# A change to a kernel

A Trainium2 kernel in raw Bass. Each change is traced through the code before it is run; then its result is given, and at the end why.

## The inputs

From the reference program:

~~~python
D_MODEL = 1024
BATCH = 1
SEQ = 512
DEPTH = 1
SSM_HEADS = 16
SSM_HEAD_DIM = 64
SSM_WIDTH = SSM_HEADS * SSM_HEAD_DIM
SSM_GROUPS = 2
SSM_STATE = 128
CONV_WIDTH = 4
CHUNK = 128
CONV_DIM = SSM_WIDTH + 2 * SSM_GROUPS * SSM_STATE
ATT_HEADS = 16
ATT_HEAD_DIM = 64
ATT_WIDTH = ATT_HEADS * ATT_HEAD_DIM
Q_BLOCK = 128
MIX_WIDTH = SSM_WIDTH + ATT_WIDTH
D_FF = 4 * D_MODEL
SPLITS = [SSM_WIDTH,
          SSM_WIDTH + CONV_DIM,
          SSM_WIDTH + CONV_DIM + SSM_HEADS,
          SSM_WIDTH + CONV_DIM + SSM_HEADS + ATT_WIDTH,
          SSM_WIDTH + CONV_DIM + SSM_HEADS + 2 * ATT_WIDTH,
          SSM_WIDTH + CONV_DIM + SSM_HEADS + 3 * ATT_WIDTH]
IN_COLS = SPLITS[-1] + ATT_HEADS
DEEPNORM_ALPHA = (2.0 * DEPTH) ** 0.25
DEEPNORM_BETA = (8.0 * DEPTH) ** -0.25
LN_EPS = 1e-5
RMS_EPS = 1e-5
HEAD_DIM = 64
N_Q_HEADS = 8
N_KV_HEADS = 2
Q_REP = N_Q_HEADS // N_KV_HEADS
ATTN_WIDTH = N_Q_HEADS * HEAD_DIM
KV_WIDTH = N_KV_HEADS * HEAD_DIM
WINDOW = 128
def setup_inputs(seed=0):
    out = dict(first_inputs(seed))
    for name, value in second_inputs(seed + 1).items():
        if name != "x":
            out[name + "_2"] = value
    return out
def setup_inputs(seed=0):
    import zlib
    import numpy as np
    out = dict(_drawn_inputs(seed))
    spreads = {}
    factors = {'conv_b': 6.241,
     'ln1_b': 2.981,
     'ln2_b': 3.117,
     'b_in_2': 3.012,
     'sinks_2': 50.595,
     'ln_v_g_2': 5.92,
     'ln_v_b_2': 25.869,
     'b_spatial_2': 4.199,
     'b_router_2': 3.664,
     'b_gate_2': 8.0,
     'b_up_2': 8.0,
     'b_down_2': 6.376,
     'ln2_b_2': 2.851,
     'b_out_2': 2.905}
    for name, (base, spread) in spreads.items():
        noise = np.random.default_rng([zlib.crc32(name.encode()), seed]).standard_normal(out[name].shape)
        drawn = base * np.exp(spread * noise) if base else spread * noise
        out[name] = __import__('jax').numpy.asarray(drawn.astype(out[name].dtype))
    for name, factor in factors.items():
        out[name] = (out[name] * factor).astype(out[name].dtype)
    return out
~~~

## The kernel

This version passes the check below. Parts that the changes do not touch are left out, as marked.

~~~python
from contextlib import ExitStack
import concourse.bass as bass
from concourse import mybir
F32 = mybir.dt.float32
BF16 = mybir.dt.bfloat16
I32 = mybir.dt.int32
U32 = mybir.dt.uint32
ALU = mybir.AluOpType
ACT = mybir.ActivationFunctionType
AX_X = mybir.AxisListType.X
P = 128
D = 1024
S = 512
T = S // P
KB = D // P
HALF = 512
# ... lines 17 to 23 left out
FG = D_FF // D
Q_HEADS = 8
WIN_COLS = 5664
C_Z, C_XBC, C_DT, C_Q, C_F = 0, 1024, 2560, 2576, 5648
ALPHA = 2.0 ** 0.25
# ... lines 29 to 34 stand in the diff
LIST = MAX_SLOTS + 1
MOST = S // CAP
SLOT = 4096
RING = 4
class Shared:
# ... lines 40 to 42 left out
def plan_weights(A):
# ... lines 44 to 48 left out
    gates = 0
# ... lines 50 to 73 left out
class Weights:
    def __init__(self, nc, ctx, A):
        self.plan = plan_weights(A)
        self.index = {c[0]: n for n, c in enumerate(self.plan)}
        self.ring = ctx.enter_context(nc.sbuf_tensor("weight_ring", [P, RING * SLOT], F32))
        self.landed = [ctx.enter_context(nc.semaphore(f"weights_landed{i}")) for i in range(RING)]
        self.used = ctx.enter_context(nc.semaphore("weights_used"))
        self.value, count = [], [0] * RING
        for n, (_, _, parts) in enumerate(self.plan):
# ... lines 83 to 85 left out
    def view(self, key):
        n = self.index[key]
        row = self.plan[n][1]
        size = sum(x[1] for x in self.plan[n][2])
        at = (n % RING) * SLOT
        return self.ring[:, at:at + size].rearrange("p (k n) -> p k n", n=row)
    def wait(self, pe, key):
        n = self.index[key]
        pe.wait_ge(self.landed[n % RING], self.value[n])
    def load(self, sp, keys):
        for key in keys:
            n = self.index[key]
            if n >= RING:
                sp.wait_ge(self.used, n - RING + 1)
            at = (n % RING) * SLOT
            for off, size, src in self.plan[n][2]:
                dst = self.ring[:, at + off:at + off + size].rearrange("p (k n) -> p k n", n=src.shape[-1])
                sp.dma_start(dst, src).then_inc(self.landed[n % RING], 16)
    def upto(self, sp, stop):
# ... lines 105 to 110 left out
    def step(ins):
        count[0] += 1
        ins.then_inc(sem, 1)
        eng.wait_ge(sem, count[0])
    return step
def bc_mid(ap, n):
    return ap.unsqueeze(1).to_broadcast([ap.shape[0], n, ap.shape[-1]])
def bc_last(ap, n):
    return ap.unsqueeze(2).to_broadcast([ap.shape[0], ap.shape[-1], n])
# ... lines 120 to 122 left out
def stage_prepare(nc, A, G):
    with ExitStack() as ctx:
        def sb(name, shape, dt=F32):
            return ctx.enter_context(nc.sbuf_tensor(name, shape, dt))
        sem = G.sem
# ... lines 128 to 139 left out
        ps = G.ps
# ... lines 141 to 150 left out
        def _(pool):
            nc.gpsimd.memset(G.ident[:], 0.0).then_inc(consts, 1)
            nc.gpsimd.memset(G.tri[:], 1.0).then_inc(consts, 1)
            nc.gpsimd.memset(G.strict[:], 1.0).then_inc(consts, 1)
            nc.gpsimd.memset(G.ones[:], 1.0).then_inc(consts, 1)
# ... lines 156 to 161 left out
            def keep(tile, op, base, step, mult, fill):
                return nc.gpsimd.affine_select(out=tile[:], in_=tile[:], compare_op=op, fill=fill, base=base,
                                               pattern=[[step, P]], channel_multiplier=mult)
            keep(G.ident, ALU.not_equal, 0, -1, 1, 1.0).then_inc(ident_ok, 1)
            keep(G.ident_bf, ALU.not_equal, 0, -1, 1, 1.0).then_inc(ident_ok, 1)
            keep(G.tri, ALU.is_ge, 0, 1, -1, 0.0).then_inc(ident_ok, 1)
            keep(G.strict, ALU.is_gt, 0, 1, -1, 0.0).then_inc(ident_ok, 1)
            keep(G.late, ALU.is_ge, 0, 1, -1, NEG).then_inc(ident_ok, 1)
            keep(G.causal_bf, ALU.is_ge, 0, -1, 1, NEG).then_inc(ident_ok, 1)
            keep(G.before_bf, ALU.is_gt, 0, 1, -1, NEG).then_inc(ident_ok, 1)
            keep(halves, ALU.is_ge, 0, 1, -HEAD, 0.0).then_inc(consts, 1)
            pool.wait_ge(consts, 10)
            keep(halves, ALU.is_ge, HEAD - 1, -1, HEAD, 0.0).then_inc(ident_ok, 1)
# ... lines 175 to 181 left out
        def _(act):
            parts = [
# ... lines 184 to 192 left out
            for r, src in parts:
                act.dma_start(prow[r:r + src.shape[0], :], src).then_inc(params_in, 16)
# ... lines 195 to 203 left out
            nc.scalar.copy(G.d_col[:], ps[:, 1, 0:KB]).then_inc(dsk_ok, 1)
            act.wait_ge(G.W.used, 4)
            for j in range(2, 4):
                nc.scalar.copy(mod_rows[32 * j:32 * j + 1, :], ps[32 * j:32 * j + 1, 2, :]).then_inc(rows_ok, 1)
# ... lines 208 to 213 left out
        def _(pe):
            pe.wait_ge(c_in, 16)
            pe.wait_ge(ident_ok, 8)
            nc.tensor.transpose(ps[:, 3, 0:KB], c_rows[:], G.ident[0:KB, 0:KB]).then_inc(c_done, 1)
# ... lines 218 to 234 left out
            nc.tensor.transpose(ps[:, 0, 0:R_ALL], prow[:], G.ident[0:R_ALL, 0:R_ALL]).then_inc(pcol_t, 1)
# ... lines 236 to 248 left out
        def _(dve):
# ... lines 250 to 255 left out
            for j in range(4):
                at = slice(4 * j, 4 * j + 4)
# ... lines 258 to 265 left out
def stage_streams(nc, A, G):
    with ExitStack() as ctx:
        def sb(name, shape, dt=F32):
            return ctx.enter_context(nc.sbuf_tensor(name, shape, dt))
        sem = G.sem
        ps = G.ps
# ... lines 272 to 283 left out
        gates = sb("gate_rows", [P, 2, HALF])
# ... lines 285 to 303 left out
        def _(pool):
# ... lines 305 to 308 left out
            for m, c0 in ((0, 2 * D), (1, 5 * D)):
                pool.dma_start(bg[:, m, :], A["b_ada"][0:1, c0:c0 + D].to_broadcast([P, D])).then_inc(G.gate_bias_in, 16)
            pool.wait_ge(g_rows, 8)
            for m in range(2):
                for h in range(2):
                    q = 64 * m + 32 * h
                    nc.gpsimd.partition_broadcast(G.gate[:, m, h * HALF:(h + 1) * HALF],
                                                  gates[q:q + 1, m, :]).then_inc(g_all, 1)
# ... lines 317 to 348 left out
        def _(pe):
# ... lines 350 to 364 left out
            def sums():
# ... lines 366 to 369 left out
                for t in range(T):
                    at = slice(t * P, (t + 1) * P)
# ... lines 372 to 403 left out
        def _(dve):
# ... lines 405 to 451 left out
            for i in range(4):
                at = slice(4 * i, 4 * i + 4)
# ... lines 454 to 456 left out
def stage_mixer(nc, A, G):
    PAIRS = ATT_HEADS // 2
# ... lines 459 to 461 left out
    with ExitStack() as ctx:
        def sb(name, shape, dt=F32):
            return ctx.enter_context(nc.sbuf_tensor(name, shape, dt))
        sem = G.sem
        ps = G.ps
        B_PROJ, B_LOG, B_TR, B_X, B_Y, B_PV = 0, 2, 4, 5, 6, 7
# ... lines 468 to 470 left out
        nb = sb("key_bias", [P, 2, S])
# ... lines 472 to 812 left out
        def sem(x):
            return G.sem(f"{name}_{x}")
        self.nc, self.G, self.gain, self.shift = nc, G, gain, shift
        self.u_ok, self.var_ok, self.root_ok = sem("u_ok"), sem("var_ok"), sem("root_ok")
        self.normed, self.step, self.gain_in = sem("normed"), sem("step"), sem("gain_in")
# ... lines 818 to 822 left out
    def load(self, eng):
        eng.dma_start(self.gb[:, 0, :], self.gain.to_broadcast([P, D])).then_inc(self.gain_in, 16)
        eng.dma_start(self.gb[:, 1, :], self.shift.to_broadcast([P, D])).then_inc(self.gain_in, 16)
    def moments(self, dve, t):
        nc, X = self.nc, self.G.X
# ... lines 828 to 838 left out
        nc, X = self.nc, self.G.X
# ... lines 840 to 844 left out
        nc, X = self.nc, self.G.X
# ... lines 846 to 853 left out
        def sb(name, shape, dt=F32):
            return ctx.enter_context(nc.sbuf_tensor(name, shape, dt))
        sem = G.sem
        ps = G.ps
        MB = 2 * KB
        sq = sb("squares", [P, 2, S])
# ... lines 860 to 946 left out
def stage_ffn(nc, A, G):
    with ExitStack() as ctx:
        def sb(name, shape, dt=F32):
            return ctx.enter_context(nc.sbuf_tensor(name, shape, dt))
        sem = G.sem
        ps = G.ps
# ... lines 953 to 960 left out
        order = [(0, 0), (1, 0), (0, 1), (2, 0), (1, 1), (3, 0), (2, 1), (3, 1)]
# ... lines 962 to 1060 left out
def stage_second(nc, A, G):
    NB = 2 * T
    with ExitStack() as ctx:
        def sb(name, shape, dt=F32):
            return ctx.enter_context(nc.sbuf_tensor(name, shape, dt))
        sem = G.sem
        ps = G.ps
# ... lines 1068 to 1112 left out
        def _(pool):
            pool.wait_ge(q["params"], 16 * 7)
            for n in range(NB):
# ... lines 1116 to 1120 left out
                if n == NB - 2:
                    pool.wait_ge(q["gn_mid"], 1)
                    for i, op in ((0, ALU.mult), (1, ALU.add)):
                        nc.gpsimd.tensor_tensor(g[:], g[:], bc_mid(lnr[:, i, :], T), op).then_inc(q["gn_ok"], 1)
# ... lines 1125 to 1128 left out
        def _(act):
# ... lines 1130 to 1158 left out
            for b in range(2):
                act.wait_ge(q["sgT_done"], 2 * b + 2)
                nc.scalar.copy(mixT[:, 4 + 2 * b + 1, :], ps[:, 4 + 2 * b + 1, :]).then_inc(q["sgT_ok"], 1)
            for t in range(T):
                ln.root(act, t)
            for k in range(0, KB, 2):
                act.wait_ge(q["turned"], KB)
                nc.scalar.copy(G.hT[:, k, :], ps[:, k, :]).then_inc(q["h_ok"], 1)
        @block.tensor
        def _(pe):
# ... lines 1169 to 1190 left out
            def token_major(n):
                key = ("g2",) if n < T else ("u2",)
                G.W.wait(pe, key)
# ... lines 1194 to 1230 left out
            def values(n):
# ... lines 1232 to 1235 left out
                for h in range(4):
                    out = ps[HEAD * (h % 2):HEAD * (h % 2) + HEAD, 6, (h // 2) * P:(h // 2 + 1) * P]
                    first = 0 if blk else 1
# ... lines 1239 to 1242 left out
            def spatial_turned():
# ... lines 1244 to 1246 left out
                nc.tensor.transpose(ps[:, 7, 0:8], bsp_rows[:], G.ident[0:8, 0:8]).then_inc(q["wt_done"], 1)
# ... lines 1248 to 1290 left out
        def _(dve):
# ... lines 1292 to 1323 left out
            def spatial_weights():
                dve.wait_ge(q["wt_done"], 1)
                for h in range(2):
                    nc.vector.tensor_tensor(wspT[:, 4 * h:4 * h + 4, :], ps[:, 4 + h, :].rearrange("p (g n) -> p g n", n=P),
                                            bc_mid(G.tri[:], 4), ALU.mult).then_inc(q["wt_ok"], 1)
                nc.vector.tensor_copy(bsp[:], ps[:, 7, 0:8]).then_inc(q["wt_ok"], 1)
            def gate_mean():
                dve.wait_ge(q["gelu_ok"], T)
                nc.vector.tensor_reduce(gs[:, 0, :], g3, AX_X, ALU.add).then_inc(q["gn_mid2"], 1)
# ... lines 1333 to 1340 left out
            def gate_scaled():
                dve.wait_ge(q["groot_ok"], 1)
                step(nc.vector.reciprocal(gs[:, 3, :], gs[:, 2, :]))
                nc.vector.tensor_tensor(g3, g3, bc_last(gs[:, 3, :], HEAD), ALU.mult).then_inc(q["gn_mid"], 1)
            sm = chain(dve, q["sm_step"])
            for n in range(NB):
# ... lines 1347 to 1357 left out
                first = 0 if n // 2 else 1
# ... lines 1359 to 1393 left out
def stage_route(nc, A, G):
    TK = T * TOP_K
    E = EXPERTS
    with ExitStack() as ctx:
        def sb(name, shape, dt=F32):
            return ctx.enter_context(nc.sbuf_tensor(name, shape, dt))
        sem = G.sem
        ps = G.ps
# ... lines 1402 to 1410 left out
        iota = sb("iota", [P, P])
        rank = sb("rank_in_slot", [P, P])
        steps = sb("slot_steps", [P, MOST - 1])
        tok_i = sb("token_int", [P, T], I32)
        tok = sb("token", [P, T])
        tok2 = sb("token_twice", [P, T])
        upper = sb("upper_half", [P, 1])
# ... lines 1418 to 1443 stand in the diff
        @block.sync
        def _(sp):
            for m, name in enumerate(("b_gate_2", "b_up_2")):
                sp.dma_start(b_rows[:, m, :], A[name][0]).then_inc(rows_in, 16)
            sp.dma_start(X.b_down[:], A["b_down_2"][0]).then_inc(rows_in, 16)
            X.prefetch(sp)
        @block.gpsimd
# ... lines 1451 to 1467 stand in the diff
            pe.wait_ge(G.router_in, 32)
            for t in range(T):
                for k in range(KB):
# ... lines 1471 to 1483 stand in the diff
            m.then_inc(q["cnt_done"], 1)
            for t in range(T):
                for b in range(t):
                    nc.tensor.matmul(ps[:, 1, t * E:(t + 1) * E], G.ones[:], mem[:, b, :], start=(b == 0), stop=False)
                m = nc.tensor.matmul(ps[:, 1, t * E:(t + 1) * E], G.strict[:], mem[:, t, :], start=(t == 0), stop=True)
            m.then_inc(q["cnt_done"], 1)
            pe.wait_ge(share_ok, 1)
# ... lines 1491 to 1504 stand in the diff
            nc.vector.tensor_copy(rank[:, 0:CAP], iota[:, 0:CAP])
            nc.vector.tensor_copy(rank[:, CAP:], iota[:, 0:CAP])
            nc.vector.tensor_scalar(steps[:], iota[:, 1:MOST], float(CAP), None, ALU.mult)
            nc.vector.tensor_scalar(upper[:], tok[:, 0:1], float(CAP), None, ALU.is_ge)
            dve.wait_ge(q["lg_done"], 1)
# ... lines 1510 to 1517 left out
            step(nc.vector.tensor_copy(idxf[:], idx[:, :, 0:TOP_K]))
            step(nc.vector.tensor_tensor(oh[:], bc_mid(iota[:, 0:E], TK), bc_last(idxf[:].rearrange("p t k -> p (t k)"), E),
                                         ALU.is_equal))
            nc.vector.tensor_reduce(mem[:], oh[:].rearrange("p (t k) e -> p t e k", k=TOP_K), AX_X, ALU.add)\
                .then_inc(q["mem_ok"], 1)
# ... lines 1523 to 1596 stand in the diff
    with ExitStack() as ctx:
        def sb(name, shape, dt=F32):
            return ctx.enter_context(nc.sbuf_tensor(name, shape, dt))
        sem = G.sem
        ps = G.ps
        xg = sb("slot_x", [P, HALF])
        xTg = sb("slot_xT_gate", [P, 4, P])
# ... lines 1604 to 1609 left out
        sg = sb("gate_sigmoid_T", [P, KB, CAP])
        hT = sb("hiddenT", [P, 4, P])
        y = sb("slot_y", [P, HALF])
        tick = sb("tick", [1, 4])
        names = ("tick_ok ids_ok x_turned xg_ok xu_ok g_copied u_copied g_turned u_turned g_biased g_clamped sg_ok gated "
                 "u_biased u_clamped hT_ok bias_sum bias_added "
# ... lines 1616 to 1621 stand in the diff
        lower, higher = slice(0, CAP), slice(CAP, P)
        block = ctx.enter_context(nc.Block())
        def loop(eng, body):
            last = eng.value_load(G.last_slot[0:1, 0:1], min_val=EXPERTS - 1, max_val=MAX_SLOTS - 1)
            body(1, True)
            with eng.Fori(2, last + 1) as i:
                body(i, False)
            return last
        def need(eng, i):
            src = G.slot_need[0:1, i:i + 1] if isinstance(i, int) else G.slot_need[0:1, bass.ds(i, 1)]
# ... lines 1632 to 1640 stand in the diff
        @block.gpsimd
        def _(pool):
            def hold(i):
                if not (isinstance(i, int) and i == 0):
                    pool.wait_ge(held, i)
                nc.gpsimd.tensor_tensor(tick[:, 1:2], tick[:, 0:1], tick[:, 0:1], ALU.add).then_inc(held, 1)
            def gather(i):
                at = slice(i, i + 1) if isinstance(i, int) else bass.ds(i, 1)
                nc.gpsimd.tensor_copy(ids[:], G.slot_tokens[:, at]).then_inc(q["ids_ok"], 1)
# ... lines 1650 to 1666 left out
        def _(act):
            def flat(tile):
                return tile[:].rearrange("p k n -> p (k n)")
            def x_for_gate(i):
                act.wait_ge(q["x_turned"], i + 1)
                nc.scalar.copy(flat(xTg), ps[:, B_X, :]).then_inc(q["xg_ok"], 1)
            def x_for_up(i):
                nc.scalar.copy(flat(xTu), ps[:, B_X, :]).then_inc(q["xu_ok"], 1)
            def gate_copy(i):
# ... lines 1676 to 1678 left out
                nc.scalar.copy(gate_tok[:], ps[:, B_G, :]).then_inc(q["g_copied"], 1)
            def up_copy(i):
# ... lines 1681 to 1683 left out
                nc.scalar.copy(up_tok[:], ps[:, B_U, :]).then_inc(q["u_copied"], 1)
            def sigmoid(i):
                act.wait_ge(q["g_clamped"], i + 1)
                nc.scalar.activation(sg[:], gt[:], ACT.Sigmoid, scale=1.702).then_inc(q["sg_ok"], 1)
            def store(i):
                act.wait_ge(q["y_ok"], i + 1)
# ... lines 1690 to 1698 stand in the diff
                up_copy(i)
                x_for_up(i + 1)
            x_for_gate(0)
            x_for_up(0)
# ... lines 1703 to 1706 left out
        def _(pe):
# ... lines 1708 to 1716 left out
            def turn_gate(i):
                pe.wait_ge(q["g_copied"], i + 1)
                if not (isinstance(i, int) and i == 0):
                    pe.wait_ge(q["g_biased"], i)
                turn(gate_tok, B_GT, "g_turned")
            def turn_up(i):
                pe.wait_ge(q["u_copied"], i + 1)
# ... lines 1724 to 1740 stand in the diff
                                                 lhs[:, k % 4, (k // 4) * CAP:(k // 4 + 1) * CAP],
                                                 X.ring[:, m, k, h * HALF:(h + 1) * HALF],
                                                 start=(k == 0), stop=(k == KB - 1))
                    x.then_inc(used[m][c], 1)
            def down(i, landed, free):
# ... lines 1746 to 1748 left out
                product(hT, B_D, 2, range(PARTS), landed)
            def body(i, first):
                zero = isinstance(i, int) and i == 0
                now = need(pe, i)
                before = None if zero else need(pe, i - 1)
# ... lines 1754 to 1774 stand in the diff
            turn_up(last)
            down(last, need(pe, last), True)
        @block.vector
        def _(dve):
            def columns(i, which):
                src = G.slot_bias[0:1, i:i + 1] if isinstance(i, int) else G.slot_bias[0:1, bass.ds(i, 1)]
                at = dve.value_load(src, min_val=0, max_val=(EXPERTS - 1) * 2 * KB)
# ... lines 1782 to 1792 left out
            def hidden(i):
# ... lines 1794 to 1802 left out
                nc.vector.scalar_tensor_tensor(out=hT[:].rearrange("p j (h c) -> p (j h) c", c=CAP), in0=up[:], scalar=1.0,
                                               in1=gt[:], op0=ALU.add, op1=ALU.mult).then_inc(q["hT_ok"], 1)
            def result(i, first):
                dve.wait_ge(q["d_done"], i + 1)
# ... lines 1807 to 1824 stand in the diff
def stage_final(nc, A, G):
    TK = T * TOP_K
    with ExitStack() as ctx:
        def sb(name, shape, dt=F32):
            return ctx.enter_context(nc.sbuf_tensor(name, shape, dt))
        sem = G.sem
# ... lines 1831 to 1837 left out
        def _(sp):
            ln.load(sp)
            for t in range(T):
                sp.wait_ge(ln.ready, t + 1)
                sp.dma_start(A["out"][0, t * P:(t + 1) * P, :], G.X[:, t, :]).then_inc(out_done, 16)
# ... lines 1843 to 1858 left out
        def _(dve):
            for c in range(TK):
# ... lines 1861 to 1866 left out
                else:
                    nc.vector.tensor_scalar(acc[:], yk[:, c % 8, :], G.gates[:, t, 0:1], None, ALU.mult).then_inc(added, 1)
                if k == TOP_K - 1:
                    dve.wait_ge(added, c + 1)
                    nc.vector.tensor_tensor(G.X[:, t, :], G.X[:, t, :], acc[:], ALU.add).then_inc(ln.u_ok, 1)
                    ln.moments(dve, t)
                    ln.norm(dve, t)
def make_shared(nc, ctx, A):
    def sb(name, shape, dt=F32):
        return ctx.enter_context(nc.sbuf_tensor(name, shape, dt))
    def sem(name):
        return ctx.enter_context(nc.semaphore(name))
    G = Shared()
    G.ps = ctx.enter_context(nc.psum_tensor("banks", [P, 8, HALF], F32))
    G.ident, G.tri, G.strict, G.ones, G.late = (sb(x, [P, P]) for x in ("ident", "tri", "strict", "ones", "late"))
    G.ident_bf, G.causal_bf, G.before_bf = (sb(x, [P, P], BF16) for x in ("ident_bf", "causal_bf", "before_bf"))
    G.pcol = sb("param_cols", [P, P])
    G.mod2 = sb("mod2_cols", [P, 2 * KB])
    G.c_act = sb("c_act", [P, KB])
    G.hT = sb("hT", [P, KB, S])
    G.sums_dram = nc.dram_tensor("running_sums", [32, S], F32)
    G.h_dram = nc.dram_tensor("h_halves", [2 * S, HALF], F32)
    G.y_dram = nc.dram_tensor("expert_rows", [MAX_SLOTS * CAP, D], F32)
    G.h_out, G.y_out, G.y_zeroed = sem("h_out"), sem("y_out"), sem("y_zeroed")
    G.sums_out, G.decays_ok, G.dtf_in = sem("sums_out"), sem("decays_ok"), sem("dtf_in")
    G.gate_bias_in, G.xg_in = sem("gate_bias_in"), sem("xg_in")
    G.choice_in = [sem(f"choice_in{i}") for i in range(8)]
    G.router_in = sem("router_in")
    return G
def run_stage(nc, A, G, stage, last=False):
    with ExitStack() as ctx:
        made = []
        def sem(name):
            made.append(ctx.enter_context(nc.semaphore(name)))
            return made[-1]
        G.sem = sem
# ... lines 1903 to 1909 left out
def build(nc, A):
    with ExitStack() as ctx:
        G = make_shared(nc, ctx, A)
        def sbc(c, name, shape, dt=F32):
            return c.enter_context(nc.sbuf_tensor(name, shape, dt))
        with ExitStack() as first:
            G.W = Weights(nc, first, A)
            with ExitStack() as gates:
# ... lines 1918 to 1932 left out
                G.X = ctx.enter_context(nc.sbuf_tensor("X", [P, T, D], F32, side="right"))
# ... lines 1934 to 1940 left out
            with ExitStack() as y:
                G.Y = sbc(y, "Y2", [P, 2, D])
                run_stage(nc, A, G, stage_second)
        G.gates = sbc(ctx, "choice_gates", [P, T, TOP_K])
        G.choice_row = sbc(ctx, "choice_row", [P, T * TOP_K], I32)
        G.slot_tokens = sbc(ctx, "slot_tokens", [P, LIST], I32)
# ... lines 1947 to 1952 stand in the diff
            run_stage(nc, A, G, stage_route)
            run_stage(nc, A, G, stage_experts)
        run_stage(nc, A, G, stage_final, last=True)
_INS = ['x', 'c', 'w_ada', 'b_ada', 'w_in', 'conv_w', 'conv_b', 'dt_bias', 'a_log', 'd_skip',
# ... lines 1957 to 1979 left out
~~~

## The check

Each version is built for the chip and then run in the instruction-level simulator with its race detector on. The run must end, and the outputs must be finite and agree with the reference within bounds. A version can fail by a data race, a semaphore race, a deadlock, NaN or inf, wrong values, a read of memory that it has not written, or a refusal by the build. The simulator fills memory that was never written with NaN and refuses most reads of bytes that still belong to an earlier tile. The race detector takes semaphore waits and drains, with what follows from them, as order. Queue order serves between TensorE's matmuls and transposes, except in the row-tile case below; on another engine it does not order a compute instruction's write after an earlier compute instruction's read, whatever the distance. It also counts as data races, when nothing orders them, two engines on one PSUM bank and 32-partition quadrant, reads included; two matmuls from different row tiles of one tiling mode into one bank and quadrant; and two Pool instructions in which different Q7 cores both read or both write the same 16 partitions, the cores being counted from each operand's start partition. A wait on an engine's compute instruction covers its earlier compute instructions. Most reads of SBUF or PSUM bytes last written under another tensor's name are refused, padding included.

## Change 1, to the kernel above

~~~diff
--- before.py
+++ after.py
@@ -29,6 +29,7 @@
 EPS = 1e-5
 NEG = -1e30
 EXPERTS = 32
+FIXED = 2
 TOP_K = 4
 CAP = 64
 MAX_SLOTS = S * TOP_K // CAP + EXPERTS - 1
@@ -1418,26 +1419,37 @@
         oh = sb("choice_onehot", [P, TK, E])
         pick = sb("picked", [P, TK, E])
         mem = sb("members", [P, T, E])
-        cnt = sb("counts", [P, E])
         cmpn = sb("count_steps", [P, E, MOST - 1])
-        nb = sb("slots_of", [P, 2, E])
-        base = sb("slot_base", [P, E])
         sel = sb("choice_position", [P, TK])
         cmpp = sb("position_steps", [P, TK, MOST - 1])
         over = sb("over", [P, TK])
         sl = sb("choice_slot", [P, TK])
         col = sb("choice_col", [P, TK])
         rowf = sb("choice_rowf", [P, TK])
-        colhot = sb("col_onehot", [P, 2, P])
-        slothot = sb("slot_token", [P, 2, LIST])
-        cmp_ = sb("slot_compare", [P, LIST, E])
+        colhot = sb("col_onehot", [P, TK, P])
+        slothot = sb("slot_token", [P, TK, LIST])
+        nrow = sb("slots_row", [P, E])
+        key = sb("order_key", [E, E])
+        sq = sb("order_square", [E, E])
+        n_col, k_col, r_col, p_col, u_col = (sb(x, [E, 1]) for x in (
+            "slots_col", "key_col", "rank_col", "place_col", "upto_col"))
+        place_i = sb("rank_of_place_int", [P, E], I32)
+        place = sb("rank_of_place", [E, E])
+        M = sb("place_onehot", [E, E])
+        diag = sb("place_diag", [E, E])
+        tab = sb("upto_and_order", [E, 2, E])
+        before = sb("slots_before", [E, E])
+        Z = sb("slot_places", [E, LIST])
+        upto = sb("upto_row", [P, 2, E])
         sef = sb("slot_expertf", [P, LIST])
+        new = sb("slot_new", [P, LIST])
         names = "lg_done iota_ok step exp_ok mem_ok cnt_done hot_ok hot_used list_done neg_ok".split()
         q = {x: sem("rt_" + x) for x in names}
         X = G.experts
         b_rows = sb("gate_up_bias_rows", [E, 2, D])
-        spread = sb("choice_share", [P, TK, E])
         share = sb("gate_matrix", [P, T, E])
+        place_ok, tab_ok, before_ok, Z_ok, hop, base_ok = (sem("rt_" + x) for x in (
+            "place_ok", "tab_ok", "before_ok", "slot_places_ok", "hop", "base_ok"))
         rows_in, bias_turned, share_ok, share_turned, tables_ok = (sem("rt_" + x) for x in (
             "bias_rows_in", "bias_turned", "share_ok", "share_turned", "tables_ok"))
         block = ctx.enter_context(nc.Block())
@@ -1451,17 +1463,21 @@
         def _(pool):
             nc.gpsimd.iota(iota_i[:], pattern=[[1, P]], base=0, channel_multiplier=0).then_inc(q["iota_ok"], 1)
             nc.gpsimd.iota(tok_i[:], pattern=[[P, T]], base=0, channel_multiplier=1).then_inc(q["iota_ok"], 1)
+            nc.gpsimd.iota(place_i[:, 0:FIXED], pattern=[[1, FIXED]], base=E - FIXED, channel_multiplier=0)\
+                .then_inc(q["iota_ok"], 1)
+            nc.gpsimd.iota(place_i[:, FIXED:], pattern=[[1, 10], [10, 3]], base=0, channel_multiplier=0)\
+                .then_inc(q["iota_ok"], 1)
         @block.scalar
         def _(act):
             for t in range(T):
                 act.wait_ge(q["neg_ok"], t + 1)
                 nc.scalar.activation(ex[:, t, :], top[:, t, 0:TOP_K], ACT.Exp, bias=neg[:, t:t + 1],
                                      accum_out=gsum[:, 0, t:t + 1]).then_inc(q["exp_ok"], 1)
+            act.wait_ge(share_turned, 1)
+            nc.scalar.copy(X.share_T[:], ps[0:E, 5, :]).then_inc(tables_ok, 1)
             act.wait_ge(bias_turned, 1)
             nc.scalar.copy(X.bias_T[:].rearrange("p (e q) -> p q e", q=2 * KB),
                            ps[:, 4, :].rearrange("p (q e) -> p q e", e=E)).then_inc(tables_ok, 1)
-            act.wait_ge(share_turned, 1)
-            nc.scalar.copy(X.share_T[:], ps[0:E, 5, :]).then_inc(tables_ok, 1)
             act.wait_ge(tables_ok, 2)
         @block.tensor
         def _(pe):
@@ -1471,13 +1487,6 @@
                     m = nc.tensor.matmul(ps[:, 0, t * E:(t + 1) * E], G.hT[:, k, t * P:(t + 1) * P], w_r[:, k, :],
                                          start=(k == 0), stop=(k == KB - 1))
             m.then_inc(q["lg_done"], 1)
-            pe.wait_ge(rows_in, 48)
-            for m in range(2):
-                for k in range(KB):
-                    at = (k % 2) * HALF + (k // 2) * P
-                    x = nc.tensor.transpose(ps[:, 4, (m * KB + k) * E:(m * KB + k + 1) * E], b_rows[:, m, at:at + P],
-                                            G.ident[0:E, 0:E])
-            x.then_inc(bias_turned, 1)
             pe.wait_ge(q["mem_ok"], 1)
             for t in range(T):
                 m = nc.tensor.matmul(ps[:, 2, 0:E], G.ones[:], mem[:, t, :], start=(t == 0), stop=(t == T - 1))
@@ -1491,14 +1500,34 @@
             for t in range(T):
                 x = nc.tensor.transpose(ps[0:E, 5, t * P:(t + 1) * P], share[:, t, :], G.ident[:])
             x.then_inc(share_turned, 1)
+            one = G.ones[0:E, :]
+            pe.wait_ge(place_ok, 1)
+            nc.tensor.matmul(ps[:, 6, 0:E], one, diag[:], start=True, stop=True).then_inc(hop, 1)
+            pe.wait_ge(tab_ok, 1)
+            nc.tensor.matmul(ps[:, 7, 0:2 * E], one, tab[:].rearrange("p a e -> p (a e)"), start=True, stop=True)
+            nc.tensor.matmul(ps[0:E, 7, 2 * E:2 * E + 1], tab[:, 0, :], G.ones[0:E, 0:1], start=True, stop=True)\
+                .then_inc(hop, 1)
+            pe.wait_ge(before_ok, 1)
+            nc.tensor.matmul(ps[:, 6, 2 * E:3 * E], one, before[:], start=True, stop=True).then_inc(hop, 1)
+            pe.wait_ge(Z_ok, 1)
+            nc.tensor.matmul(ps[:, 7, 4 * E:4 * E + LIST], one, Z[:], start=True, stop=True).then_inc(hop, 1)
+            pe.wait_ge(rows_in, 48)
+            for m in range(2):
+                for k in range(KB):
+                    at = (k % 2) * HALF + (k // 2) * P
+                    x = nc.tensor.matmul(ps[:, 4, (m * KB + k) * E:(m * KB + k + 1) * E], b_rows[:, m, at:at + P], M[:],
+                                         start=True, stop=True)
+            x.then_inc(bias_turned, 1)
             for c in range(TK):
-                pe.wait_ge(q["hot_ok"], c + 1)
-                nc.tensor.matmul(ps[:, 3, 0:LIST], colhot[:, c % 2, :], slothot[:, c % 2, :], start=(c == 0),
-                                 stop=(c == TK - 1)).then_inc(q["hot_used"], 1)
+                pe.wait_ge(q["hot_ok"], c // 8 + 1)
+                x = nc.tensor.matmul(ps[:, 3, 0:LIST], colhot[:, c, :], slothot[:, c, :], start=(c == 0), stop=(c == TK - 1))
+            x.then_inc(q["list_done"], 1)
         @block.vector
         def _(dve):
             step = chain(dve, q["step"])
-            dve.wait_ge(q["iota_ok"], 2)
+            dve.wait_ge(q["iota_ok"], 4)
+            nc.vector.tensor_copy(place[:], place_i[0:E, :])
+            nc.vector.memset(new[:, 0:1], 0.0)
             step(nc.vector.tensor_copy(iota[:], iota_i[:]))
             step(nc.vector.tensor_copy(tok[:], tok_i[:]))
             nc.vector.tensor_scalar(tok2[:], tok[:], 2.0, None, ALU.mult)
@@ -1523,74 +1552,94 @@
             dve.wait_ge(q["exp_ok"], T)
             step(nc.vector.reciprocal(gsum[:, 1, :], gsum[:, 0, :]))
             step(nc.vector.tensor_tensor(G.gates[:], ex[:], bc_last(gsum[:, 1, :], TOP_K), ALU.mult))
-            step(nc.vector.tensor_tensor(spread[:], oh[:], bc_last(G.gates[:].rearrange("p t k -> p (t k)"), E), ALU.mult))
-            nc.vector.tensor_reduce(share[:], spread[:].rearrange("p (t k) e -> p t e k", k=TOP_K), AX_X, ALU.add)\
+            step(nc.vector.tensor_tensor(pick[:], oh[:], bc_last(G.gates[:].rearrange("p t k -> p (t k)"), E), ALU.mult))
+            nc.vector.tensor_reduce(share[:], pick[:].rearrange("p (t k) e -> p t e k", k=TOP_K), AX_X, ALU.add)\
                 .then_inc(share_ok, 1)
             dve.wait_ge(q["cnt_done"], 1)
-            step(nc.vector.tensor_copy(cnt[:], ps[:, 2, 0:E]))
-            step(nc.vector.tensor_tensor(cmpn[:], bc_last(cnt[:], MOST - 1), bc_mid(steps[:], E), ALU.is_gt))
-            step(nc.vector.tensor_reduce(base[:], cmpn[:], AX_X, ALU.add))
-            step(nc.vector.tensor_scalar(nb[:, 0, :], base[:], 1.0, None, ALU.add))
-            step(nc.vector.tensor_copy(base[:], nb[:, 0, :]))
-            a, s = 0, 1
-            while s < E:
-                nc.vector.tensor_copy(nb[:, 1 - a, 0:s], nb[:, a, 0:s])
-                step(nc.vector.tensor_tensor(nb[:, 1 - a, s:], nb[:, a, s:], nb[:, a, 0:E - s], ALU.add))
-                a, s = 1 - a, 2 * s
-            upto = nb[:, a, :]
-            step(nc.vector.tensor_tensor(base[:], upto, base[:], ALU.subtract))
-            nc.vector.tensor_scalar(G.last_slot[:], upto[:, E - 1:E], -1.0, None, ALU.add)
-            nc.vector.tensor_copy(G.end_slot[:], upto)
-            step(nc.vector.tensor_tensor(cmp_[:], bc_mid(upto, LIST), bc_last(iota[:, 0:LIST], E), ALU.is_le))
-            step(nc.vector.tensor_reduce(sef[:], cmp_[:], AX_X, ALU.add))
-            step(nc.vector.tensor_scalar(sef[:], sef[:], float(E - 1), None, ALU.min))
-            nc.vector.tensor_scalar(G.slot_bias[:], sef[:], 2.0 * KB, None, ALU.mult)
-            nc.vector.tensor_scalar(G.slot_need[:], sef[:], 16.0, 16.0, ALU.mult, ALU.add)
+            step(nc.vector.tensor_tensor(cmpn[:], bc_last(ps[:, 2, 0:E], MOST - 1), bc_mid(steps[:], E), ALU.is_gt))
+            step(nc.vector.tensor_reduce(nrow[:], cmpn[:], AX_X, ALU.add))
+            step(nc.vector.tensor_scalar(nrow[:], nrow[:], 1.0, None, ALU.add))
+            eye, numbers, own = G.ident[0:E, 0:E], iota[0:E, 0:E], tok[0:E, 0:1]
+            nc.vector.scalar_tensor_tensor(out=key[:], in0=nrow[0:E, :], scalar=float(E), in1=numbers, op0=ALU.mult,
+                                           op1=ALU.subtract)
+            step(nc.vector.tensor_tensor(sq[:], nrow[0:E, :], eye, ALU.mult))
+            nc.vector.tensor_scalar(key[:, 0:FIXED], numbers[:, 0:FIXED], -1.0, None, ALU.mult)
+            step(nc.vector.tensor_reduce(n_col[:], sq[:], AX_X, ALU.add))
+            step(nc.vector.tensor_tensor(sq[:], key[:], eye, ALU.mult))
+            step(nc.vector.tensor_reduce(k_col[:], sq[:], AX_X, ALU.add))
+            step(nc.vector.tensor_scalar(sq[:], key[:], k_col[:, 0:1], None, ALU.is_gt))
+            step(nc.vector.tensor_reduce(r_col[:], sq[:], AX_X, ALU.add))
+            step(nc.vector.tensor_scalar(M[:], place[:], r_col[:, 0:1], None, ALU.is_equal))
+            step(nc.vector.tensor_tensor(sq[:], M[:], numbers, ALU.mult))
+            step(nc.vector.tensor_reduce(p_col[:], sq[:], AX_X, ALU.add))
+            nc.vector.tensor_scalar(diag[:], eye, p_col[:, 0:1], None, ALU.mult).then_inc(place_ok, 1)
+            nc.vector.tensor_scalar(tab[:, 0, :], numbers, p_col[:, 0:1], n_col[:, 0:1], ALU.is_ge, ALU.mult)
+            nc.vector.tensor_scalar(tab[:, 1, :], M[:], own, None, ALU.mult).then_inc(tab_ok, 1)
             dve.wait_ge(q["cnt_done"], 2)
             oh4 = oh[:].rearrange("p (t k) e -> p t k e", k=TOP_K)
             pick4 = pick[:].rearrange("p (t k) e -> p t k e", k=TOP_K)
             for t in range(T):
                 x = nc.vector.tensor_tensor(pick4[:, t], oh4[:, t], bc_mid(ps[:, 1, t * E:(t + 1) * E], TOP_K), ALU.mult)
+            dve.wait_ge(hop, 1)
+            nc.vector.tensor_scalar(before[:], ps[0:E, 6, 0:E], p_col[:, 0:1], n_col[:, 0:1], ALU.is_gt, ALU.mult)\
+                .then_inc(before_ok, 1)
             step(x)
             step(nc.vector.tensor_reduce(sel[:], pick[:], AX_X, ALU.add))
+            dve.wait_ge(hop, 2)
+            nc.vector.tensor_copy(upto[:], ps[:, 7, 0:2 * E].rearrange("p (a e) -> p a e", e=E))
+            step(nc.vector.tensor_copy(u_col[:], ps[0:E, 7, 2 * E:2 * E + 1]))
+            nc.vector.tensor_scalar(Z[:], iota[0:E, 0:LIST], u_col[:, 0:1], None, ALU.is_ge).then_inc(Z_ok, 1)
             step(nc.vector.tensor_tensor(cmpp[:], bc_last(sel[:], MOST - 1), bc_mid(steps[:], TK), ALU.is_ge))
             step(nc.vector.tensor_reduce(over[:], cmpp[:], AX_X, ALU.add))
-            step(nc.vector.scalar_tensor_tensor(out=col[:], in0=over[:], scalar=-float(CAP), in1=sel[:], op0=ALU.mult,
-                                                op1=ALU.add))
-            step(nc.vector.tensor_tensor(pick[:], oh[:], bc_mid(base[:], TK), ALU.mult))
+            nc.vector.scalar_tensor_tensor(out=col[:], in0=over[:], scalar=-float(CAP), in1=sel[:], op0=ALU.mult, op1=ALU.add)
+            dve.wait_ge(hop, 3)
+            step(nc.vector.tensor_tensor(pick[:], oh[:], bc_mid(ps[:, 6, 2 * E:3 * E], TK), ALU.mult))
             step(nc.vector.tensor_reduce(sl[:], pick[:], AX_X, ALU.add))
             step(nc.vector.tensor_tensor(sl[:], sl[:], over[:], ALU.add))
-            for c in range(TK):
-                if c >= 2:
-                    dve.wait_ge(q["hot_used"], c - 1)
-                nc.vector.tensor_scalar(colhot[:, c % 2, :], rank[:], col[:, c:c + 1], None, ALU.is_equal)
-                nc.vector.tensor_scalar(slothot[:, c % 2, :], iota[:, 0:LIST], sl[:, c:c + 1],
-                                        tok2[:, c // TOP_K:c // TOP_K + 1], ALU.is_equal, ALU.mult).then_inc(q["hot_ok"], 1)
+            for h in range(2):
+                at = slice(8 * h, 8 * h + 8)
+                nc.vector.tensor_tensor(colhot[:, at, :], bc_mid(rank[:], 8), bc_last(col[:, at], P), ALU.is_equal)
+                step(nc.vector.tensor_tensor(slothot[:, at, :], bc_mid(iota[:, 0:LIST], 8), bc_last(sl[:, at], LIST),
+                                             ALU.is_equal))
+                x = slothot[:, at, :].rearrange("p (t k) s -> p t (k s)", k=TOP_K)
+                nc.vector.tensor_tensor(x, x, bc_last(tok2[:, 2 * h:2 * h + 2], TOP_K * LIST), ALU.mult)\
+                    .then_inc(q["hot_ok"], 1)
             step(nc.vector.scalar_tensor_tensor(out=rowf[:], in0=sl[:], scalar=float(CAP), in1=col[:], op0=ALU.mult,
                                                 op1=ALU.add))
             nc.vector.tensor_copy(G.choice_row[:], rowf[:])
-            dve.wait_ge(q["hot_used"], TK)
+            nc.vector.tensor_scalar(G.last_slot[:], upto[:, 0, E - 1:E], -1.0, None, ALU.add)
+            nc.vector.tensor_copy(G.end_slot[:], upto[:, 0, :])
+            nc.vector.tensor_copy(G.order[:], upto[:, 1, :])
+            dve.wait_ge(hop, 4)
+            step(nc.vector.tensor_scalar(sef[:], ps[:, 7, 4 * E:4 * E + LIST], float(E - 1), None, ALU.min))
+            nc.vector.tensor_scalar(G.slot_bias[:], sef[:], 2.0 * KB, None, ALU.mult)
+            nc.vector.tensor_scalar(G.slot_need[:], sef[:], 16.0, 16.0, ALU.mult, ALU.add)
+            step(nc.vector.tensor_tensor(new[:, 1:], sef[:, 1:], sef[:, 0:LIST - 1], ALU.subtract))
+            nc.vector.tensor_scalar(G.slot_source[:], new[:], float(3 * KB * D), None, ALU.mult)
+            dve.wait_ge(q["list_done"], 1)
             step(nc.vector.tensor_scalar(G.slot_tokens[:], ps[:, 3, 0:LIST], upper[:, 0:1], None, ALU.add))
 class Experts:
     MATS = 3
     PARTS = 4
     def __init__(self, nc, ctx, A):
         self.A = A
-        self.ring = ctx.enter_context(nc.sbuf_tensor("expert_ring", [P, self.MATS, KB, D], F32))
+        self.ring = ctx.enter_context(nc.sbuf_tensor("expert_ring", [P, self.MATS + 1, KB, D], F32))
         self.bias_T = ctx.enter_context(nc.sbuf_tensor("expert_bias_T", [P, EXPERTS * 2 * KB], F32))
         self.b_down = ctx.enter_context(nc.sbuf_tensor("b_down_rows", [EXPERTS, D], F32))
         self.share_T = ctx.enter_context(nc.sbuf_tensor("gate_matrix_T", [EXPERTS, S], F32))
         self.landed = [[ctx.enter_context(nc.semaphore(f"expert_landed{m}_{c}")) for c in range(self.PARTS)]
                        for m in range(self.MATS)]
-    def load(self, sp, m, c, e):
+    def load(self, sp, m, c, e, place=None):
         w = self.A[("w_gate_2", "w_up_2", "w_down_2")[m]][0]
         k0, nk = c * KB // self.PARTS, KB // self.PARTS
-        src = w[e, k0 * P:(k0 + nk) * P, :].rearrange("(k p) n -> p k n", p=P)
-        sp.dma_start(self.ring[:, m, k0:k0 + nk, :], src).then_inc(self.landed[m][c], 16)
+        src = w[bass.ds(e, 1), k0 * P:(k0 + nk) * P, :].rearrange("a (k p) n -> p (a k) n", p=P)
+        sp.dma_start(self.ring[:, m if place is None else place, k0:k0 + nk, :], src).then_inc(self.landed[m][c], 16)
     def prefetch(self, sp):
         for m in range(self.MATS):
             for c in range(self.PARTS):
                 self.load(sp, m, c, 0)
+        for c in range(self.PARTS):
+            self.load(sp, 0, c, 1, self.MATS)
 def stage_experts(nc, A, G):
     X = G.experts
     PARTS = X.PARTS
@@ -1616,6 +1665,7 @@
                  "y_ok").split()
         q = {x: sem("ex_" + x) for x in names}
         held = sem("ex_held")
+        moved = [sem(f"ex_gate_moved{c}") for c in range(PARTS)]
         used = [[sem(f"ex_{x}_used{c}") for c in range(PARTS)] for x in ("gate", "up", "down")]
         q["g_done"], q["u_done"], q["d_done"] = (x[PARTS - 1] for x in used)
         B_G, B_U, B_D, B_X, B_GT, B_UT = 0, 1, 2, 3, 4, 5
@@ -1632,9 +1682,15 @@
             return eng.value_load(src, min_val=16, max_val=16 * EXPERTS)
         @block.sync
         def _(sp):
-            for e in range(1, EXPERTS):
-                end = sp.value_load(G.end_slot[0:1, e - 1:e], min_val=e, max_val=MAX_SLOTS)
-                for m in range(X.MATS):
+            for p in range(1, EXPERTS):
+                end = sp.value_load(G.end_slot[0:1, p - 1:p], min_val=p, max_val=MAX_SLOTS)
+                e = sp.value_load(G.order[0:1, p:p + 1], min_val=0, max_val=EXPERTS - 1)
+                if p + 1 < EXPERTS:
+                    following = sp.value_load(G.order[0:1, p + 1:p + 2], min_val=0, max_val=EXPERTS - 1)
+                    for c in range(PARTS):
+                        sp.wait_ge(moved[c], end)
+                        X.load(sp, 0, c, following, X.MATS)
+                for m in range(1, X.MATS):
                     for c in range(PARTS):
                         sp.wait_ge(used[m][c], end)
                         X.load(sp, m, c, e)
@@ -1690,9 +1746,20 @@
                 for h in range(2):
                     act.dma_start(G.y_dram[bass.ds(i * CAP, CAP), h * HALF:(h + 1) * HALF],
                                   y[h * CAP:(h + 1) * CAP, :]).then_inc(G.y_out, 16)
+            def move_gate(i):
+                at = G.slot_source[0:1, i:i + 1] if isinstance(i, int) else G.slot_source[0:1, bass.ds(i, 1)]
+                source = act.value_load(at, min_val=0, max_val=3 * KB * D)
+                landed = need(act, i)
+                flat_ring = X.ring[:].rearrange("p m k n -> p (m k n)")
+                size = KB * D // PARTS
+                for c in range(PARTS):
+                    act.wait_ge(X.landed[0][c], landed)
+                    nc.scalar.copy(flat_ring[:, c * size:(c + 1) * size], flat_ring[:, bass.ds(source + c * size, size)])\
+                        .then_inc(moved[c], 1)
             def body(i, first):
                 gate_copy(i)
                 x_for_gate(i + 1)
+                move_gate(i + 1)
                 if not (isinstance(i, int) and i == 0):
                     store(i - 1)
                 sigmoid(i)
@@ -1724,17 +1791,19 @@
                 if not (isinstance(i, int) and i == 0):
                     pe.wait_ge(q["u_biased"], i)
                 turn(up_tok, B_UT, "u_turned")
-            def bias_sums():
-                for t in range(T):
-                    if t >= 2:
-                        pe.wait_ge(q["bias_added"], t - 1)
-                    for h in range(2):
-                        m = nc.tensor.matmul(ps[:, 6 - 2 * (t % 2) + h, :], X.share_T[:, t * P:(t + 1) * P],
-                                             X.b_down[:, h * HALF:(h + 1) * HALF], start=True, stop=True)
-                    m.then_inc(q["bias_sum"], 1)
-            def product(lhs, bank, m, parts, landed):
+            def bias_sum(t):
+                if t:
+                    pe.wait_ge(q["bias_added"], t)
+                for h in range(2):
+                    m = nc.tensor.matmul(ps[:, 6 + h, :], X.share_T[:, t * P:(t + 1) * P],
+                                         X.b_down[:, h * HALF:(h + 1) * HALF], start=True, stop=True)
+                m.then_inc(q["bias_sum"], 1)
+            def product(lhs, bank, m, parts, landed, slot=None):
                 for c in parts:
-                    pe.wait_ge(X.landed[m][c], landed)
+                    if slot is None:
+                        pe.wait_ge(X.landed[m][c], landed)
+                    else:
+                        pe.wait_ge(moved[c], slot)
                     for k in range(c * KB // PARTS, (c + 1) * KB // PARTS):
                         for h in range(2):
                             x = nc.tensor.matmul(ps[h * CAP:(h + 1) * CAP, bank, :],
@@ -1754,21 +1823,22 @@
                 pe.wait_ge(q["xg_ok"], i + 1)
                 if not zero:
                     pe.wait_ge(q["g_copied"], i)
-                product(xTg, B_G, 0, range(PARTS // 2), now)
+                product(xTg, B_G, 0, range(PARTS // 2), now, None if zero else i)
                 if not zero:
                     turn_up(i - 1)
                 turn_x(i + 1)
-                product(xTg, B_G, 0, range(PARTS // 2, PARTS), now)
+                product(xTg, B_G, 0, range(PARTS // 2, PARTS), now, None if zero else i)
                 if not zero:
                     down(i - 1, before, not first)
-                else:
-                    pe.wait_ge(q["bias_added"], T)
+                if first:
+                    bias_sum(0 if zero else 2)
                 turn_gate(i)
                 pe.wait_ge(q["xu_ok"], i + 1)
                 if not zero:
                     pe.wait_ge(q["u_copied"], i)
                 product(xTu, B_U, 1, range(PARTS), now)
-            bias_sums()
+                if first:
+                    bias_sum(1 if zero else 3)
             turn_x(0, True)
             body(0, True)
             last = loop(pe, body)
@@ -1807,18 +1877,24 @@
                 if not first:
                     dve.wait_ge(G.y_out, i * 32)
                 nc.vector.tensor_copy(y[:], ps[:, B_D, :]).then_inc(q["y_ok"], 1)
+            def add_bias(t):
+                dve.wait_ge(q["bias_sum"], t + 1)
+                x = G.X[:, t, :].rearrange("p (h n) -> p h n", h=2)
+                nc.vector.scalar_tensor_tensor(out=x, in0=x, scalar=ALPHA, in1=ps[:, 6:8, :], op0=ALU.mult, op1=ALU.add)\
+                    .then_inc(q["bias_added"], 1)
             def body(i, first):
                 hidden(i - 1)
                 result(i - 1, first)
                 dve.wait_ge(q["hT_ok"], i)
+                if first:
+                    add_bias(2)
                 gate(i)
+                if first:
+                    add_bias(3)
             dve.wait_ge(G.h_out, 16 * T)
-            for t in range(T):
-                dve.wait_ge(q["bias_sum"], t + 1)
-                x = G.X[:, t, :].rearrange("p (h n) -> p h n", h=2)
-                nc.vector.scalar_tensor_tensor(out=x, in0=x, scalar=ALPHA, in1=ps[:, 6 - 2 * (t % 2):8 - 2 * (t % 2), :],
-                                               op0=ALU.mult, op1=ALU.add).then_inc(q["bias_added"], 1)
+            add_bias(0)
             gate(0)
+            add_bias(1)
             last = loop(dve, body)
             hidden(last)
             result(last, False)
@@ -1947,6 +2023,8 @@
         G.slot_bias = sbc(ctx, "slot_bias_at", [P, LIST], I32)
         G.slot_need = sbc(ctx, "slot_need", [P, LIST], I32)
         G.end_slot = sbc(ctx, "end_slot", [P, EXPERTS], I32)
+        G.order = sbc(ctx, "expert_order", [P, EXPERTS], I32)
+        G.slot_source = sbc(ctx, "slot_source", [P, LIST], I32)
         G.last_slot = sbc(ctx, "last_slot", [P, 1], I32)
         with ExitStack() as e:
             G.experts = Experts(nc, e, A)
~~~

### Trace

1. The hunks in order.
   - `FIXED = 2` is added.
   - Route tiles: `colhot` and `slothot` grow to TK=16 pages. `cmp_`, `spread`, `cnt`, `nb` and `base` go. Small E×E tables come in, and so do semaphores `place_ok, tab_ok, before_ok, Z_ok, hop, base_ok`.
   - Pool: two iotas into `place_i`. ACT: the two table copies swap order.
   - PE route: bias transposes become matmuls with `M` in bank 4. Four hops use banks 6 and 7. The list matmuls in bank 3 wait on `hot_ok` per half.
   - DVE route: ordering by slot count, `G.order`, `G.slot_source`.
   - `Experts`: the ring gains place 3, `load` takes `place`, `prefetch` adds four loads.
   - Expert stage: `moved[4]`, SP loads the next gate matrix into place 3, ACT `move_gate` copies it to place 0, PE waits on `moved`, and bias sums spread over two slots in banks 6 and 7.
   - Two new tables are added in `build`.

2. Space. LIST is 64 and MOST is 8. The printed persistent tiles are: shared 20320 (with `hT` 16384), X 16384, choice and slot tables 1412. Experts takes 131072 + 2048 + 4096 + 2048 = 139264. The sum is 177380 bytes. Printed route tiles: 1104 + 6272 + 14484 + 8704 = 30564. That makes 207944, and the nine left-out lines plausibly hold about 2480, giving about 210.4 kB. The limit is about 208 KiB. It fits on the printed lines with about 2.5 kB over; the left-out lines prevent an exact total.

3. Order of places. Keys are `n*32 - e`, at least 1 for e≥2, and 0 and -1 for experts 0 and 1. Ranks of experts 0 and 1 are therefore 30 and 31. `place_i` holds 30, 31, then 0,10,20,1,11,21,…, which covers 0..29 once. Expert 0 is at place 0 and expert 1 at place 1, matching the prefetch of experts 0 and 1.

4. DVE hazards in the ordering. `key` is written, then a stepped `sq` follows, whose self-wait covers it. The overwrite of `key[:, 0:FIXED]` is covered by the stepped `n_col`. Each rewrite of `sq` follows a stepped reduce. `pick` is rewritten after the `share` reduce, with many stepped instructions between. Is `before` disturbed by `step(x)` attaching to an earlier instruction? It carries its own `before_ok` and PE waits for that.

5. Hops. Bank 6 columns 0:32 are read by DVE after `hop` 1; PE writes columns 64:96 only after `before_ok`, which follows that read. Bank 7 is read after `hop` 2; PE's next write waits for `Z_ok`, after the stepped `u_col` read. DVE reads columns 128:192 after `hop` 4. No PE write to either bank is free to meet a DVE read.

6. Values. `tab[:,0]` sums to inclusive slot ends, `before` to exclusive bases, and `Z` counts finished places. `sef` rises by at most 1 since every expert has a slot, so `new` is 0 or 1 and `slot_source` is 0 or 24576. The largest end is 24576 + 3·2048 + 2048 = 32768, the ring's size. Bias columns go through `M` into place order and `slot_bias` uses places. `share_T` and `b_down` stay in expert order on both sides, so the numbers agree.

7. Hot pages. `hot_ok` reaches 1 after pages 0..7 and 2 after 8..15. PE waits 1 for c=0..7 and 2 for c=8..15. The in-place multiply follows a step. `list_done` rides on the last matmul.

8. Bias sums. PE body 0 does sum 0, then sum 1 after `bias_added`≥1. Body 1 does sum 2 after 2 and sum 3 after 3. DVE does add 0, gate 0, add 1, then in body 1 result(0), add 2, gate 1, add 3. Could DVE wait for a sum behind a PE wait on DVE? Gate 0 needs `turn_gate(0)`, which follows sum 0; sum 2 follows `down(0)`, which result(0) needs. No cycle, and banks 6 and 7 are apart from 0..5.

9. Moving the gate. `move_gate(i + 1)` follows `gate_copy(i)`, whose waiting line is left out, and also `x_for_gate(i + 1)`. It adds 1 to each `moved[c]` per slot from slot 1, so `moved[c]`=i at slot i, which is what PE's `slot` asks. SP's `sp.wait_ge(moved[c], end)` means the first slot of place p has been copied out of place 3 before place 3 is overwritten. For p=1 with one slot in place 0, `end`=1: `move_gate(1)` waits `landed`≥32, copies, and the load to 48 starts. For p=31 nothing follows. The copy for `last + 1` has source 0 and waits 512, the total, so it does not hang.

10. The first trip of `landed[0][c]`. Prefetch runs `self.load(sp, m, c, 0)` and then, with no wait, `self.load(sp, 0, c, 1, self.MATS)`. Both do `.then_inc(self.landed[m][c], 16)` with m=0, so two DMAs are in flight on one semaphore. At slot 0, `need(pe, 0)` is 0·16+16 = 16, and PE does `pe.wait_ge(X.landed[m][c], landed)`, because `slot` is None when `zero`. Can the second load's increments meet the wait for 16?

11. The Trainium skill's DMA page states that up to 16 engines each post their own increment. It adds that when two DMAs in flight share a semaphore, early completions of the later one may fill the count before the earlier has landed, and that being on one queue orders nothing. So 16 at `landed[0][0]` may be a mixture, and PE may read place 0 before it is complete.

12. Does another line close it? In the earlier version each further load waited for `used[m][c]`, so PE had already consumed the previous count. That wait protects the later place-3 loads through `moved`, but the prefetch pair has none. No printed line waits for 32 before PE's wait for 16. The stage boundary in `run_stage` is left out, and nothing printed there waits on `landed`. If slot 1 still belongs to place 0, ACT's `move_gate(1)` also waits for only 16. The question stays open and becomes the finding.

13. Weighing. Ordering, hops, bank use, ring addresses and the handshake on `moved` hold. The fault is the wait for 16 on `landed[0][c]`, which increments from two unordered DMAs can meet; it is present on every schedule as a structure. A possible data race on place 0 is its consequence. A pass would require the checker to treat the two prefetch loads as ordered, or an unseen boundary wait. The forecast is a semaphore race.

Verdict before the run: it fails with a semaphore race (chance of passing: 27 in 100).

### Result

The version failed with a semaphore race.

~~~text
SemaphoreRace: PE (I-9507) waits for semaphore $158 expert_landed0_0 >= 16, which can be met by SP (I-6302) (incremented it to 16) and also by SP (I-6314) (incremented it to 32): on hardware the wait may pass after either.
~~~

## Trying a fix

Step 10 found this. In the message, semaphore $158 is `landed[0][0]`, I-9507 is PE's wait at slot 0, I-6302 is SP's load into place 0, and I-6314 is the load into place 3. The second load needs to follow the first one's full count.

~~~diff
--- before.py
+++ after.py
@@ -1640,4 +1640,5 @@
                 self.load(sp, m, c, 0)
         for c in range(self.PARTS):
+            sp.wait_ge(self.landed[0][c], 16)
             self.load(sp, 0, c, 1, self.MATS)
 def stage_experts(nc, A, G):
~~~

For each `c`, the increments from 16 to 32 now follow those that PE's wait counts, so they cannot help meet it. Later loads into place 3 already follow `moved[c]`. SP waits only on loads it has issued, so no cycle arises, and no tile, semaphore or total count changes. The remaining risk is a fault in the gate copies or bias sums that the first message hid; the printed waits cover both. Chance of passing: 86 in 100.

The patched version passed the check.

The run confirms that the added wait closes the race under the checker; the patched version was not run on a chip. It cures the fault. It gives up the overlap of each load into place 3 with the load of the same part into place 0. A separate semaphore for place 3, with the waits in `move_gate` recounted, could keep it, so "needs to follow" holds only while the two loads share a semaphore and a wait asks for the earlier count alone. "the printed waits cover both" is false: the wait in `gate_copy` is left out.

## Why change 1 failed

The rule is the Trainium skill's, on its DMA page: engines post their increments separately, so two DMAs in flight on one semaphore can fill a count before the first has landed. The page reports stale reads from this on trn2, so a chip could read unfinished weights (not run). Before the change, each reload of matrix 0 waited on `used[m][c]`, which PE raised only after its own wait.

The trace in hindsight. The forecast was right. Steps 10 and 12 decided it, with the rule on shared semaphores in step 11.

Step 11 is false where it says that "being on one queue orders nothing". Within one ring a later packet's write comes after an earlier packet's read. What is not ordered there is a read or a write after an earlier write, and nothing is ordered across engines. The step's conclusion stands, since the two loads are spread over engines that finish independently.

Step 2 is false. "14484" should be 14612: `colhot` and `slothot` take 12288 and the tiles from `nrow` to `new`, with `sef` among them, 2324. So "30564" should be 30692 and "207944" should be 208072. The step's conclusion of a fit still rested on a guess of 2480 bytes for left-out lines; with it, about 2,300 bytes remain.

Step 9 leaned on the left-out wait in `gate_copy`, and step 12 left open whether an unseen stage boundary waits. The failing run shows that no boundary wait closes the race. The patched version, which differs by one wait, settles under the checker the doubts about space, hops, `moved` and the bias sums.

To carry over. When a change adds a DMA on the semaphore of an earlier one, look for a wait that asks for the earlier count alone. The later increments must be ordered after that wait or after the increments that it counts; otherwise give the second DMA its own semaphore. A wait for the total of both is safe.
